# A change to a kernel

A Trainium2 kernel in Tile for eight cores. Each change is traced through the code before it is run; then its result is given, and at the end why.

## The inputs

From the reference program:

~~~python
D_MODEL = 1024
BATCH = 1
SEQ = 512
DEPTH = 2
GRID_W = 64
CTX_LEN = 256
N_MIXERS = 2
N_SSD_LAYERS = (DEPTH + 1) // 2
N_POOL_LAYERS = DEPTH // 2
EPS = 1e-6
SSD_D_INNER = 2 * D_MODEL
SSD_HEAD_DIM = 64
SSD_HEADS = SSD_D_INNER // SSD_HEAD_DIM
SSD_GROUPS = 8
SSD_HPG = SSD_HEADS // SSD_GROUPS
SSD_STATE = 128
SSD_CONV = 5
SSD_CHUNK = 128
SSD_BC_DIM = SSD_GROUPS * SSD_STATE
SSD_CONV_DIM = SSD_D_INNER + 2 * SSD_BC_DIM
SSD_IN_DIM = SSD_D_INNER + SSD_CONV_DIM + 2 * SSD_HEADS
POOL_WINDOWS = (2, 4, 8, 16)
POOL_GROUPS = len(POOL_WINDOWS)
POOL_GROUP_DIM = D_MODEL // POOL_GROUPS
PEER_HEADS = 8
PEER_NKEYS = 128
PEER_EXPERTS = PEER_NKEYS * PEER_NKEYS
PEER_DKEY = 256
PEER_HALF = PEER_DKEY // 2
PEER_TOPK = 16
PEER_BLOCK = 128
kernel_name = 'hybrid_ssd_pool_peer_dit'
~~~

The reference program's inputs, by name, type and shape, before any split over the cores:

~~~text
x: bfloat16 [1, 512, 1024]
c: bfloat16 [1, 1024]
ctx: bfloat16 [1, 256, 1024]
c_ctx: bfloat16 [1024]
mod_w: bfloat16 [2, 1024, 6144]
mod_b: bfloat16 [2, 6144]
norm_w: bfloat16 [2, 2, 1024]
ssd_in_w: bfloat16 [1, 1024, 6208]
ssd_conv_w: bfloat16 [1, 5, 4096]
ssd_conv_b: bfloat16 [1, 4096]
ssd_dt_bias: bfloat16 [1, 2, 32]
ssd_a_log: bfloat16 [1, 2, 32]
ssd_d: bfloat16 [1, 32]
ssd_norm_w: bfloat16 [1, 2048]
ssd_out_w: bfloat16 [1, 2048, 1024]
pool_w: bfloat16 [1, 4, 256, 256]
pool_scale: bfloat16 [1, 1024]
peer_q_w: bfloat16 [2, 1024, 2048]
peer_keys: bfloat16 [2, 8, 2, 128, 128]
peer_u: bfloat16 [2, 16384, 1024]
peer_v: bfloat16 [2, 16384, 1024]
final_norm_w: bfloat16 [1024]
~~~

## The kernel

This version passes the check below. Parts that the changes do not touch are left out, as marked.

~~~python
import numpy as np
import ml_dtypes
import concourse.bass as bass
from concourse import mybir
from contextlib import ExitStack
BF = mybir.dt.bfloat16
F32 = mybir.dt.float32
U32 = mybir.dt.uint32
I32 = mybir.dt.int32
AF = mybir.ActivationFunctionType
OP = mybir.AluOpType
AX = mybir.AxisListType
RG = [list(range(8))]
EPS = 1e-6
ds = bass.ds
NPB = ml_dtypes.bfloat16
RECTS = ((0, 1, 16), (1, 2, 8), (2, 4, 5), (4, 8, 3), (8, 16, 1))
NC = 54
def input_shard_spec():
    a = ("core_a", "core_b", "hbm")
    return {
        "peer_u": (None, a, None),
# ... lines 23 to 34 left out
def _consts():
# ... lines 36 to 48 left out
    iot = np.tile(np.repeat(127.0 - np.arange(128, dtype=np.float32), 16)[None], (128, 1))
    rank = np.tile(np.repeat(15.0 - np.arange(16, dtype=np.float32), 16)[None], (128, 1))
# ... lines 51 to 56 left out
    ci = np.tile(np.array(codes, np.int32)[None], (128, 1))
# ... lines 58 to 61 left out
        def win(n):
            m = np.zeros((n, n), np.float32)
            for t in range(n):
                a, b = max(t - lo, 0), min(t + hi + 1, n)
                m[t, a:b] = 1.0 / (b - a)
            return m
# ... lines 68 to 75 left out
def _body(tc, ins, outs, dbg=None):
    nc = tc.nc
    V, S, G, T, SY = nc.vector, nc.scalar, nc.gpsimd, nc.tensor, nc.sync
    if dbg is None:
        def _nodbg(*a):
            pass
# ... lines 82 to 96 left out
    with cp as cpool, wp as wpool, pp as psum:
        def mm_ps(shape=(128, 512), dt=F32, tag="mm", bufs=4):
            return psum.tile(list(shape), dt, name=tag, tag=tag, bufs=bufs)
        def tp_ps(shape, dt=BF):
            return psum.tile(list(shape), dt, name="tp", tag="tp", bufs=2)
        def sm_ps(shape, dt=F32):
            return psum.tile(list(shape), dt, name="sm", tag="sm", bufs=2)
        cb = cpool.tile([128, 256], BF, name="cb")
        identb = cb[:, 0:128]
        onesb = cb[:, 128:256]
        io = cpool.tile([128, 2304], BF, name="io")
        iot = io[:, 0:2048].rearrange("p (n t) -> p n t", t=16)
        rank = io[:, 2048:2304].rearrange("p (a k) -> p a k", k=16)
        ci = cpool.tile([128, 128 + NC], I32, name="ci")
        vc = cpool.tile([128, 128], F32, name="vc")
        vc2 = cpool.tile([128, 42], F32, name="vc2")
        selid = cpool.tile([128, 64], BF, name="selid")
        epst = cpool.tile([128, 2], F32, name="epst")
        V.memset(epst[:], EPS)
        mall0 = cpool.tile([128, 8, 32], F32, name="mall0")
        m0v = cpool.tile([128, 16, 2], F32, name="m0v")
        mrs = cpool.tile([128, 80], F32, name="mrs")
        xT = cpool.tile([128, 8, 64], F32, name="xT")
        gsn = cpool.tile([128, 2, 8], F32, name="gsn")
        def nw(l, n):
            return vc[:, (l * 2 + n) * 8:(l * 2 + n) * 8 + 8]
        def mcol(l, c):
            o = l * 48 + c * 8 - 16
            return mrs[:, o:o + 8]
        def rsqrt(pool, ap, scale, shape, tg):
            m_ = pool.tile(shape, F32, name="rq_m" + tg)
            S.activation(m_[:], ap, AF.Ln, bias=epst[0:shape[0], 0:1], scale=scale)
            rq[0] = S.activation(m_[:], m_[:], AF.Exp, scale=-0.5)
            return m_
        def table(after=None, name="natural_log_exp_and_others"):
            t_ = S.preload_act_table_set(name)
            if after is not None:
                tc.add_manual_dep(t_.ins, after.ins.name, nosync, reason="after the last use of the other table")
        UT = wpool.tile([128, 8, 2048], BF, name="UT")
        QW = wpool.tile([128, 2, 8, 256], BF, name="QW")
        KT = wpool.tile([128, 4, 128], BF, name="KT")
        NU = 12
# ... lines 139 to 143 left out
        def keep_warm(n, after, ps=None):
            w_ps = ps or mm_ps()
            for i in range(n):
                w_ = T.matmul(w_ps[:], lhsT=QW[:, 0, 0, 0:128], rhs=QW[:, 0, 0:2, :].rearrange("p a b -> p (a b)"), start=True, stop=True)
                if i == 0:
                    tc.add_manual_dep(w_.ins, after.ins.name, nosync, reason="fills a wait")
        W = {}
        nosync = mybir.DependencyInfo(mybir.DependencyClass.NoSync, mybir.DependencyReason.DATA)
        def load_v(l, gate):
            VW = W["pool"].tile([128, 16, 1024], BF, name="VW", tag="VW")
            W["V"] = VW
            vv = ins["peer_v"][l].rearrange("(e p) d -> p e d", p=128)
            V.tensor_copy(VW[0:1, :, 0:1].rearrange("p (a b) c -> p a (b c)", b=2)[:, :, 0:1], gate.unsqueeze(1).to_broadcast([1, 8, 1]))
            for j in range(8):
                d = (sdma if j else SY.dma_start)(out=VW[:, j * 2:(j + 1) * 2, :], in_=vv[:, j * 2:(j + 1) * 2, :])
                if j == 0:
                    behind[0] = d
        def sdma(**kw):
            d = SY.dma_start(**kw)
            tc.add_manual_dep(d.ins, behind[0].ins.name, nosync, reason="queued behind the exchange")
            return d
        def un_tile():
            return wpool.tile([128, 1024], BF, name="un", bufs=NU)
        def load_qk():
            kn = un_tile()
            sdma(out=kn[:, 0:512].rearrange("p (a c) -> p a c", a=4), in_=ins["peer_keys"].rearrange("l h k n c -> n (l h k) c"))
            kp = tp_ps([128, 4, 128])
            for i in range(4):
                T.transpose(kp[:, i, :], kn[:, i * 128:(i + 1) * 128], identb)
            S.copy(KT[:], kp[:])
            sdma(out=selid[:], in_=sd_d[ds(pid, 1), :, :].rearrange("o p t -> (o p) t"))
            qv = ins["peer_q_w"].rearrange("l (k p) n -> l p k n", p=128)
            for l in range(2):
                sdma(out=QW[:, l], in_=qv[l])
        def load_u(l, es, after=None, evs=(None, None)):
            uv = ins["peer_u"][l].rearrange("(e p) d -> p e d", p=128)
            for e in es:
# ... lines 181 to 183 left out
                for k in range(8):
                    t_ = T.transpose(up[:, k, :], un[:, k * 128:(k + 1) * 128], identb)
                    if k == 0 and after is not None:
                        tc.add_manual_dep(t_.ins, after.ins.name, nosync, reason="fills the gaps of the critical path")
                last_t[0] = t_
                act = e % 5 in (1, 4)
                c_ = (S.copy if act else V.tensor_copy)(UT[:, :, e * 128:(e + 1) * 128], up[:])
                if evs[act] is not None:
                    tc.add_manual_dep(c_.ins, evs[act].ins.name, nosync, reason="the critical path goes first")
        def tok_rstd(pool, tsl, n):
            sq = pool.tile([128, 8, 48], BF, name="sqg", tag="gs_", bufs=3)
            S.activation(sq[:, :, 0:n], xT[:, :, tsl], AF.Square)
            ss = sm_ps([64, 1])
            for k in range(8):
                T.matmul(ss[0:n, :], lhsT=sq[:, k, 0:n], rhs=onesb[:, 0:1], start=(k == 0), stop=(k == 7))
            return rsqrt(pool, ss[0:n, :], 1.0 / 1024, [n, 1], "t%d" % n)
        def gathered(pool, src, n, name):
            if n * 8 <= 128:
                dst = pool.tile([n * 8, 1024], BF, name=name, tag="gs_", bufs=3)
                o_, pat = dst[:], "R p f -> S (R p) f"
            else:
                dst = pool.tile([n, 8, 1024], BF, name=name, tag="gra")
                o_, pat = dst[:], "R p f -> S p R f"
            with tc.collective(replica_groups=RG, shared_outs=[o_], sems=1) as cc:
                inc = cc.remote_dma_broadcast_einops(o_, src, remote_sem=cc.sems[0], repeat=pat)
                cc.wait_inc(cc.sems[0], inc, acquire=[o_])
            return dst
        def rms_mod(l, pool, shift_c, fill):
            sq = pool.tile([128, 8, 64], BF, name="sq")
# ... lines 213 to 215 left out
            xg = pool.tile([128, 8, 64], F32, name="xg")
# ... lines 217 to 220 left out
            for k in range(8):
                s_mm = T.matmul(ss[:], lhsT=onesb, rhs=sq[:, k, :], start=(k == 0), stop=(k == 7))
            rstd = rsqrt(pool, ss[:], 1.0 / 1024, [128, 64], "a")
            if l:
                load_u(1, range(8, 11), after=anchor[0], evs=(lastx[0], rq[0]))
            rb = rstd[:].unsqueeze(1).to_broadcast([128, 4, 64])
            hb = pool.tile([128, 2, 4, 64], BF, name="hb")
# ... lines 228 to 231 left out
            if l == 0:
                load_u(0, range(6, 11), after=anchor[0], evs=(hb_i, rq[0]))
            fill(s_mm, (hb_i, rq[0]))
            if l:
                keep_warm(6, last_t[0])
            return hb
        with tc.sbuf_pool(name="ssd", bufs=1) as sp:
            cf = sp.tile([128, 528], F32, name="cf")
            identf, trif, ntrif, onesf = (cf[:, i * 128:(i + 1) * 128] for i in range(4))
            cb2 = sp.tile([128, 256], BF, name="cb2")
            mask2 = (cb2[:, 0:128], cb2[:, 128:256])
            ow = sp.tile([128, 2, 1024], BF, name="ow")
            hvr = sp.tile([1, 20], BF, name="hvr")
            dl = sp.tile([128, 8, 128], BF, name="dl")
            dr = sp.tile([128, 2, 4, 128], BF, name="dr")
            ee = sp.tile([128, 8, 512], BF, name="ee")
            dgd = sp.tile([128, 2, 128], BF, name="dgd")
            mw1 = sp.tile([128, 10240], BF, name="mw1")
            dts = sp.tile([128, 6, 8], F32, name="dts")
            dtw = sp.tile([128, 6, 8], F32, name="dtw")
            wu = sp.tile([128, 3, 6, 8], F32, name="wu")
            u2 = sp.tile([128, 8, 4], F32, name="u2")
            cx = sp.tile([128, 4, 512], BF, name="cx")
            cctx = sp.tile([128, 3, 256], BF, name="cctx")
            sz = sp.tile([128, 2, 512], BF, name="sz")
            xo = sp.tile([64, 1024], BF, name="xo")
            with tc.sbuf_pool(name="ssdb", bufs=1) as sb:
                iw = sb.tile([128, 8, 512], BF, name="iw")
                iwz = sp.tile([128, 8, 256], BF, name="iwz")
                iwd = sb.tile([128, 8, 64], BF, name="iwd")
                wv = ins["ssd_in_w"][0].rearrange("(k p) n -> p k n", p=128)
                hT = sp.tile([128, 8, 768], BF, name="hT")
                with tc.sbuf_pool(name="ssda", bufs=1) as sa:
                    xin = sa.tile([128, 6, 1024], BF, name="xin")
                    mw = sa.tile([128, 2048], BF, name="mw")
                    crow = sa.tile([128, 2], BF, name="crow")
                    vrow = sa.tile([128, 128], BF, name="vrow")
                    vrow2 = sa.tile([24, 128], BF, name="vrow2")
                    vrow3 = sp.tile([18, 128], BF, name="vrow3")
# ... lines 271 to 291 left out
                    ssq = sb.tile([128, 6], F32, name="ssq")
                    sqs = []
                    def sumsq(t):
                        sqd = sa.tile([128, 1024], BF, name="sqd", bufs=2)
                        if t not in (1, 4):
                            S.activation(sqd[:], xin[:, t], AF.Square, accum_out=ssq[:, t:t + 1])
                        else:
                            sq_i = V.scalar_tensor_tensor(out=sqd[:], in0=xin[:, t], scalar=1.0, in1=xin[:, t],
                                                   op0=OP.mult, op1=OP.mult, accum_out=ssq[:, t:t + 1])
                            sqs.append(sq_i)
                    for t in range(4):
                        sumsq(t)
                    scb = sp.tile([128, 2], BF, name="scb")
                    th_c = sa.tile([128, 2], F32, name="th_c")
# ... lines 306 to 312 left out
                    me = sp.tile([128, 16, 2], F32, name="me")
# ... lines 314 to 317 left out
                    tc.add_manual_dep(sqs[0].ins, me_i.ins.name, nosync, reason="order of arrival")
# ... lines 319 to 332 left out
                    gsx = sb.tile([128, 2, 8], F32, name="gsx")
                    for v in range(2):
                        gsx_i = V.scalar_tensor_tensor(out=gsx[:, v], in0=m0v[:, 8:16, v], scalar=1.0, in1=nw(0, 0), op0=OP.add, op1=OP.mult)
                    dg = sa.tile([128, 6, 128], BF, name="dg")
                    def normalizers(a, b):
                        rsx = rsqrt(sb, ssq[:, a:b], 1.0 / 1024, [128, b - a], "x%d" % a)
                        for t in range(a, b):
                            dg_i = V.tensor_scalar(dg[:, t], identb, rsx[:, t - a:t - a + 1], None, OP.mult)
                            if True:
                                tc.add_manual_dep(dg_i.ins, gsx_i.ins.name, nosync, reason="order of arrival")
                    normalizers(0, 4)
                    iwdt = sb.tile([128, 8, 2, 4], BF, name="iwdt")
                    first = lambda i_: tc.add_manual_dep(i_.ins, mr_i.ins.name, nosync, reason="Pool waits for the exchange first")
# ... lines 346 to 360 left out
                    def warm(n):
                        for i in range(n):
                            w_ = T.matmul(warm_ps[:], lhsT=mw[:, 0:128], rhs=mw[:, 256:768], start=True, stop=True)
                            if i == 0:
                                tc.add_manual_dep(w_.ins, me_mm.ins.name, nosync, reason="after the modulation vectors")
# ... lines 366 to 373 left out
                    for k in range(13):
# ... lines 375 to 391 left out
                        if k == 2:
                            for t in (4, 5):
                                sumsq(t)
                            tc.add_manual_dep(sqs[1].ins, ev_i.ins.name, nosync, reason="order of arrival")
# ... lines 396 to 413 left out
                        if kd >= 0:
                            for c in range(4, 6):
                                T.matmul(dtp[:, c, :], lhsT=hT[:, kd, c * 128:(c + 1) * 128], rhs=iwdt[:, kd].rearrange("p d h -> p (d h)"),
                                         start=False, stop=(kd == 7 and c == 5))
                            T.matmul(dp2[:, 0:256], lhsT=iw[:, kd, 256:384], rhs=hT[:, kd, 512:768], start=(kd == 0), stop=(kd == 7))
                    hv_ps = sm_ps([128, 18])
# ... lines 420 to 422 left out
                    hv = sp.tile([128, 18], F32, name="hv")
# ... lines 424 to 430 left out
                diag = sb.tile([128, 20, 128], BF, name="diag")
                for m in (2, 3, 0, 1):
                    dia_i = G.tensor_tensor(out=diag[:, m * 5:m * 5 + 5], in0=identb.unsqueeze(1).to_broadcast([128, 5, 128]),
                                    in1=(vc2[:, 4 + m:14:2] if m < 2 else vc2[:, 12 + m:24:2]).unsqueeze(2).to_broadcast([128, 5, 128]), op=OP.mult)
                    tc.add_manual_dep(dia_i.ins, iwdt_i.ins.name, nosync, reason="dt goes first")
                px = sb.tile([128, 4, 516], BF, name="px")
                pc = sb.tile([128, 3, 260], BF, name="pc")
# ... lines 438 to 442 left out
                G.memset(pc[:, :, 258:260], 0.0)
                S.copy(px[:, 2, 2:514], dp1[:])
                S.copy(pc[:, 2, 2:258], dp2[:, 0:256])
                def proj(m, ctxp=True):
                    p1 = mm_ps() if m else p0
                    for k in range(8 if m else 0):
                        T.matmul(p1[:], lhsT=iw[:, k, m * 128:(m + 1) * 128], rhs=hT[:, k, 0:512], start=(k == 0), stop=(k == 7))
                    S.copy(px[:, m, 2:514], p1[:])
                    if ctxp:
                        proj_ctx(m)
                def proj_ctx(m):
                    p2 = mm_ps()
                    for k in range(8):
                        T.matmul(p2[:, 0:256], lhsT=iw[:, k, m * 128:(m + 1) * 128], rhs=hT[:, k, 512:768], start=(k == 0), stop=(k == 7))
                    S.copy(pc[:, m, 2:258], p2[:, 0:256])
                def conv(m, on_ctx):
                    p3 = mm_ps()
                    n = 256 if on_ctx else 512
                    for k in range(5):
                        T.matmul(p3[:, 0:n], lhsT=diag[:, m * 5 + k, :], rhs=pc[:, m, k:k + n] if on_ctx else px[:, m, k:k + n],
                                 start=(k == 0), stop=(k == 4))
                    def silu():
                        S.activation(cctx[:, m, :] if on_ctx else cx[:, m, :], p3[:, 0:n], AF.Silu, bias=vc2[:, m:m + 1])
                    return silu
                e1 = sb.tile([128, 6, 8], F32, name="e1")
                ae = sb.tile([128, 8], F32, name="ae")
# ... lines 469 to 473 left out
                av = sb.tile([128, 6, 8], F32, name="av")
                V.scalar_tensor_tensor(out=av[:], in0=dts[:], scalar=-1.0, in1=ae[:].unsqueeze(1).to_broadcast([128, 6, 8]),
                                       op0=OP.mult, op1=OP.mult)
                lnd = sb.tile([128, 4, 8], F32, name="lnd")
# ... lines 478 to 481 left out
                mt = sd.tile([128, 4, 512], BF, name="mt")
                sin = sd.tile([128, 2, 4, 256], BF, name="sin")
                td = sd.tile([128, 2, 4, 256], BF, name="td")
                state = [None]
                def step(i):
# ... lines 487 to 494 left out
                    if i:
                        st = sd.tile([128, 512], F32, name="st", bufs=2)
# ... lines 497 to 504 left out
                    if i < 3:
                        S.copy(pair, src.rearrange("p (d q) -> p d q", d=2))
                def off(i):
                    o_ = mm_ps()
                    for d in range(2):
                        c = 3 - i if d else i
                        T.matmul(o_[:, d * 256:(d + 1) * 256], lhsT=cx[:, 3, c * 128:(c + 1) * 128], rhs=sin[:, d, c, :], start=True, stop=True)
                    V.tensor_tensor(out=td[:].rearrange("p d c q -> p (d c) q")[:, i:8 - i:7 - 2 * i, :].rearrange("p d (h q) -> p d h q", h=4),
                                    in0=o_[:].rearrange("p (d h q) -> p d h q", d=2, h=4),
                                    in1=u2[:, i:8 - i:7 - 2 * i, :].unsqueeze(3).to_broadcast([128, 2, 4, 64]), op=OP.mult)
                def gate(m, ks):
                    if ks[0] == 0:
                        zps[m] = mm_ps()
                    for k in ks:
                        T.matmul(zps[m][:], lhsT=iwz[:, k, m * 128:(m + 1) * 128], rhs=hT[:, k, 0:512], start=(k == 0), stop=(k == 7))
                def gate_out(m):
                    th = sp.tile([128, 512], F32, name="th", bufs=2)
                    S.activation(th[:], zps[m][:], AF.Tanh, scale=0.5)
                    G.tensor_scalar(th[:], th[:], 0.5, 0.5, OP.mult, OP.add)
                    V.tensor_tensor(out=sz[:, m, :], in0=zps[m][:], in1=th[:], op=OP.mult)
                zps = {}
                xw = sd.tile([128, 6, 2, 256], BF, name="xw")
                xt = sp.tile([128, 6, 3, 128], BF, name="xt")
                def tokens(c, dirs, eng):
                    src = cx[:, :, c * 128:(c + 1) * 128] if c < 4 else cctx[:, :, (c - 4) * 128:(c - 3) * 128]
                    tpx = tp_ps([128, 3, 128])
                    for m in range(3):
                        T.transpose(tpx[:, m, :], src[:, m, :], identb)
                    S.copy(xt[:, c], tpx[:])
                    nd = len(dirs)
                    eng.tensor_tensor(out=xw[:, c, dirs[0]:dirs[0] + nd].rearrange("p d (h q) -> p d h q", h=4),
                                      in0=xt[:, c, 0:2, :].rearrange("p a b -> p (a b)").rearrange("p (h q) -> p h q", h=4).unsqueeze(1).to_broadcast([128, nd, 4, 64]),
                                      in1=dtw[:, c, dirs[0] * 4:dirs[0] * 4 + nd * 4].rearrange("p (d h) -> p d h", d=nd).unsqueeze(3).to_broadcast([128, nd, 4, 64]),
                                      op=OP.mult)
                def decay(i):
                    r = i // 2 + (i % 2) * 4
                    d_ps = mm_ps()
                    T.matmul(d_ps[:], lhsT=dl[:, r, :], rhs=dr[:, r // 4].rearrange("p c l -> p (c l)"), start=True, stop=False)
                    T.matmul(d_ps[:], lhsT=identb, rhs=mask2[r // 4].unsqueeze(1).to_broadcast([128, 4, 128]), start=False, stop=True)
                    S.activation(ee[:, r, :], d_ps[:], AF.Exp)
                    if i % 2:
                        h = i // 2
                        G.tensor_tensor(out=ee[:, h], in0=ee[:, h], in1=ee[:, 4 + h], op=OP.add)
# ... lines 548 to 556 left out
                csb = sb.tile([128, 3, 6, 8], F32, name="csb")
# ... lines 558 to 560 left out
                csr = sb.tile([128, 2, 2, 4, 4], F32, name="csr")
# ... lines 562 to 583 left out
                rem = sb.tile([32, 2, 128], F32, name="rem")
                hi2 = sb.tile([32, 2, 128], BF, name="hi2")
                csp = sb.tile([96, 2, 128], BF, name="csp")
# ... lines 587 to 621 left out
                gt = sp.tile([128, 512], BF, name="gt")
                S.copy(gt[:], gt_ps[:])
                m2_ps = tp_ps([128, 80], F32)
                for f in range(80):
                    T.matmul(m2_ps[:, f:f + 1], lhsT=mw1[:, f * 128:(f + 1) * 128], rhs=scb[:, 0:1], start=True, stop=True)
                me1 = sp.tile([128, 80], F32, name="me1")
                V.tensor_copy(me1[:], m2_ps[:])
                mall1 = sp.tile([128, 8, 80], F32, name="mall1")
                with tc.collective(replica_groups=RG, shared_outs=[mall1[:]], sems=1) as cc:
                    (rv,) = cc.sems
                    inc = cc.remote_dma_broadcast_einops(mall1[:], me1[:], remote_sem=rv, repeat="R p f -> S p R f")
                    cc.wait_inc(rv, inc, acquire=[mall1[:]])
                step(2)
                decay(2)
                decay(3)
                off(0)
                step(3)
                decay(4)
                decay(5)
                off(1)
                gate(0, range(8))
                gate_out(0)
                decay(6)
                decay(7)
                for h in range(4):
                    V.tensor_tensor(out=mt[:, h], in0=ee[:, h], in1=gt[:], op=OP.mult)
                off(2)
                off(3)
                gate(1, range(8))
                gate_out(1)
                xo_ps = tp_ps([128, 8, 64])
                for k in range(8):
                    T.transpose(xo_ps[:, k, :], xo[:, k * 128:(k + 1) * 128], identb[0:64, 0:64])
                S.copy(xT[:], xo_ps[:])
                vt3 = tp_ps([128, 18])
                T.transpose(vt3[:], vrow3[:], identb[0:18, 0:18])
                V.tensor_copy(vc2[:, 24:42], vt3[:])
                dbg("cx", cx[:])
                y_pss = [sm_ps([128, 512]) for _ in range(2)]
                for j in range(2):
                    T.matmul(y_pss[j][:], lhsT=dgd[:, j], rhs=cx[:, j, :], start=True, stop=False)
                    for hh in range(2):
                        for c in range(4):
                            T.matmul(y_pss[j][hh * 64:hh * 64 + 64, c * 128:(c + 1) * 128], lhsT=xt[:, c, j, hh * 64:hh * 64 + 64],
                                     rhs=mt[:, 2 * j + hh, c * 128:(c + 1) * 128], start=False, stop=False)
                V.tensor_reduce(out=mrs[:], in_=mall1[:].rearrange("p r f -> p f r"), axis=AX.X, op=OP.add)
                V.tensor_tensor(out=mrs[:], in0=mrs[:], in1=vc[:, 48:128], op=OP.add)
                for l in range(2):
                    V.scalar_tensor_tensor(out=gsn[:, l], in0=mcol(l, 4), scalar=1.0, in1=nw(l, 1), op0=OP.add, op1=OP.mult)
                table()
                vb = sp.tile([128, 2, 512], BF, name="vb")
                vsq = sp.tile([128, 2, 512], BF, name="vsq")
                for j in range(2):
                    V.tensor_scalar(ow[:, j, :], ow[:, j, :], vc2[:, 24 + j:25 + j], None, OP.mult)
                for j in range(2):
                    for d, c in ((0, 0), (1, 3), (0, 1), (1, 2), (0, 2), (1, 1), (0, 3), (1, 0)):
                        T.matmul(y_pss[j][:, c * 128:(c + 1) * 128], lhsT=td[:, d, c, j * 128:(j + 1) * 128], rhs=identb,
                                 start=False, stop=(d == 1 and c == 0))
                    V.tensor_tensor(out=vb[:, j, :], in0=y_pss[j][:], in1=sz[:, j, :], op=OP.mult)
                    S.activation(vsq[:, j, :], vb[:, j, :], AF.Square)
                ms.close()
                dbg("vb", vb[:])
                mstk.close()
            with tc.sbuf_pool(name="ssdd", bufs=1, reuse_waits="tile") as sd:
                halves = (range(0, 4), range(4, 9))
                ys = [sd.tile([128, 8, len(h), 64], BF, name="ys%d" % h[0]) for h in halves]
                yr = sd.tile([128, 72, 64], BF, name="yr")
                yrs = [yr[:, 0:32].rearrange("p (r n) t -> p r n t", r=8), yr[:, 32:72].rearrange("p (r n) t -> p r n t", r=8)]
                with tc.collective(replica_groups=RG, shared_outs=[yr[:]], sems=2) as cc:
                    for i, h in enumerate(halves):
                        for n in h:
                            o_ps = mm_ps()
                            for j in range(2):
                                o_mm = T.matmul(o_ps[:], lhsT=onesb if n == 8 else ow[:, j, n * 128:(n + 1) * 128],
                                                rhs=vsq[:, j, :] if n == 8 else vb[:, j, :], start=(j == 0), stop=(j == 1))
                            o3 = o_ps[:].rearrange("p (s t) -> p s t", s=8)
                            yn = ys[i][:, :, n - h[0], :]
                            if n == 8:
                                S.copy(yn, o3)
                            elif n % 2:
                                V.tensor_scalar(yn, o3, mcol(0, 2)[:, n:n + 1], None, OP.mult)
                            else:
                                S.activation(yn, o3, AF.Copy, scale=mcol(0, 2)[:, n:n + 1])
                        inc = cc.remote_dma_broadcast_einops(yrs[i].rearrange("p r n t -> p r (n t)"), ys[i][:].rearrange("p s n t -> p s (n t)"),
                                                             remote_sem=cc.sems[i], rearrange="R P S F -> S P R F")
                        cc.wait_inc(cc.sems[i], inc, acquire=[yrs[i]])
                reds = []
                for i in range(2):
                    red = mm_ps()
                    n = len(halves[i]) * 64
                    for R in range(8):
                        r_mm = anchor[0] = T.matmul(red[:, 0:n], lhsT=identb, rhs=yrs[i][:, R].rearrange("p n t -> p (n t)"), start=(R == 0), stop=(R == 7))
                    reds.append(red)
                rs = rsqrt(sd, reds[1][:, 256:320], 1.0 / 2048, [128, 64], "y")
                yo = sd.tile([128, 8, 64], F32, name="yo")
                for i in range(2):
                    hs = slice(i * 4, i * 4 + 4)
                    V.tensor_tensor(out=yo[:, hs], in0=reds[i][:, 0:256].rearrange("p (n t) -> p n t", n=4),
                                    in1=rs[:].unsqueeze(1).to_broadcast([128, 4, 64]), op=OP.mult)
                    V.tensor_tensor(out=xT[:, hs], in0=xT[:, hs], in1=yo[:, hs], op=OP.add)
                dbg("xa0", xT[:])
        load_u(0, range(0, 6), after=o_mm)
        load_qk()
        stk = ExitStack()
        W["pool"] = stk.enter_context(tc.sbuf_pool(name="vw", bufs=1))
        sdma(out=io[:], in_=io_d[:, :])
        sdma(out=ci[:], in_=ci_d[:, :])
        NP = 4
        TP = 64 // NP
        def peer(l, fill, fill2, tail):
            with tc.sbuf_pool(name="peer%d" % l, bufs=1) as sp:
                hb = rms_mod(l, sp, 3, fill)
                dbg("hh%d" % l, hb[:].rearrange("p h k t -> p (h k) t"))
                ha = sp.tile([128, 2, 8, 4, 64], BF, name="ha", tag="ha")
                with tc.collective(replica_groups=RG, shared_outs=[ha[:]], sems=2) as cc:
                    for h in range(2):
                        inc = cc.remote_dma_broadcast_einops(ha[:, h].rearrange("p r k t -> p r (k t)"), hb[:, h].rearrange("p k t -> p (k t)"),
                                                             remote_sem=cc.sems[h], repeat="R p f -> S p R f")
                        cc.wait_inc(cc.sems[h], inc, acquire=[ha[:, h]])
                def hk(k):
                    return ha[:, k // 4, :, k % 4, :]
                load_v(l, ha[0:1, 1, 0, 0, 0:1])
                qT = sp.tile([128, 2, 512], BF, name="qT")
                qps = [mm_ps() for _ in range(2)]
                for h in range(2):
                    for half in range(2):
                        for k in range(h * 4, h * 4 + 4):
                            T.matmul(qps[half][:], lhsT=QW[:, l, k, half * 128:(half + 1) * 128], rhs=hk(k), start=(k == 0), stop=(k == 7))
                S.copy(qT[:, 0], qps[0][:])
                V.tensor_copy(qT[:, 1], qps[1][:])
                sc_ = sp.tile([128, 8, 128], F32, name="sc_")
                for half in range(2):
                    sps = mm_ps()
                    for tb in range(4):
                        T.matmul(sps[:, tb * 128:(tb + 1) * 128], lhsT=qT[:, half, tb * 128:(tb + 1) * 128], rhs=KT[:, l * 2 + half, :],
                                 start=True, stop=True)
                    V.scalar_tensor_tensor(out=sc_[:, half * 4:(half + 1) * 4, :].bitcast(I32),
                                           in0=sps[:].bitcast(I32).rearrange("p (a b) -> p a b", a=4), scalar=-128,
                                           in1=ci[:, 0:128].unsqueeze(1).to_broadcast([128, 4, 128]),
                                           op0=OP.bitwise_and, op1=OP.bitwise_or)
                tv = sp.tile([128, 8, 16], F32, name="tv")
                for s_ in range(8):
                    tmp = sp.tile([128, 128], F32, name="tmp", bufs=2)
                    V.max(out=tv[:, s_, 0:8], in_=sc_[:, s_, :])
                    V.match_replace(out=tmp[:], in_to_replace=tv[:, s_, 0:8], in_values=sc_[:, s_, :], imm_value=-3e38)
                    V.max(out=tv[:, s_, 8:16], in_=tmp[:])
                tic = sp.tile([128, 8, 16], I32, name="tic")
                V.tensor_scalar(tic[:], tv[:].bitcast(I32), 127, None, OP.bitwise_and)
                ce = sp.tile([128, 8, 16, 16], BF, name="ce", tag="o2", bufs=2)
                with tc.high_priority():
                    S.copy(ce[:], tic[:].unsqueeze(3).to_broadcast([128, 8, 16, 16]))
                cand = sp.tile([128, 4, NC], F32, name="cand")
                o = 0
                for a0, a1, nb in RECTS:
                    n = (a1 - a0) * nb
                    V.tensor_tensor(out=cand[:, :, o:o + n].rearrange("p q (a b) -> p q a b", b=nb),
                                    in0=tv[:, 0:4, a0:a1].unsqueeze(3).to_broadcast([128, 4, a1 - a0, nb]),
                                    in1=tv[:, 4:8, 0:nb].unsqueeze(2).to_broadcast([128, 4, a1 - a0, nb]), op=OP.add)
                    o += n
                V.scalar_tensor_tensor(out=cand[:].bitcast(I32), in0=cand[:].bitcast(I32), scalar=-256,
                                       in1=ci[:, 128:128 + NC].unsqueeze(1).to_broadcast([128, 4, NC]),
                                       op0=OP.bitwise_and, op1=OP.bitwise_or)
                top = sp.tile([128, 4, 16], F32, name="top")
                for q in range(4):
                    tmp2 = sp.tile([128, NC], F32, name="tmp2", bufs=2)
                    V.max(out=top[:, q, 0:8], in_=cand[:, q])
                    V.match_replace(out=tmp2[:], in_to_replace=top[:, q, 0:8], in_values=cand[:, q], imm_value=-3e38)
                    V.max(out=top[:, q, 8:16], in_=tmp2[:])
                pk = sp.tile([128, 4, 16, 3], BF, name="pk")
                ex = sp.tile([128, 4, 16], F32, name="ex")
                V.tensor_tensor(out=ex[:], in0=top[:], in1=top[:, :, 0:1].to_broadcast([128, 4, 16]), op=OP.subtract)
                with tc.high_priority():
                    S.activation(ex[:], ex[:], AF.Exp)
                pa = sp.tile([128, 2, 64], I32, name="pa")
                tb_ = top[:].rearrange("p a b -> p (a b)").bitcast(I32)
                V.tensor_scalar(pa[:, 0, :], tb_, 4, 15, OP.logical_shift_right, OP.bitwise_and)
                V.tensor_scalar(pa[:, 1, :], tb_, 15, None, OP.bitwise_and)
                pab = sp.tile([128, 8, 16], BF, name="pab")
                V.tensor_copy(pab[:], pa[:].rearrange("p w (q k) -> p (w q) k", k=16))
                eq = sp.tile([128, 8, 16, 16], BF, name="eq", tag="o1", bufs=2)
                V.tensor_tensor(out=eq[:], in0=pab[:].unsqueeze(2).to_broadcast([128, 8, 16, 16]),
                                in1=rank.unsqueeze(1).to_broadcast([128, 8, 16, 16]), op=OP.is_equal)
                V.tensor_tensor(out=eq[:], in0=eq[:], in1=ce[:], op=OP.mult)
                for m in (8, 4, 2):
                    V.tensor_tensor(out=eq[:, :, 0:m, :], in0=eq[:, :, 0:m, :], in1=eq[:, :, m:2 * m, :], op=OP.add)
                eqw = eq[:].rearrange("p (w q) a k -> p w q a k", w=2)
                for w in range(2):
                    V.tensor_tensor(out=pk[:, :, :, w], in0=eqw[:, w, :, 0, :], in1=eqw[:, w, :, 1, :], op=OP.add)
                zz = sp.tile([128, 4], F32, name="zz")
                V.tensor_reduce(out=zz[:], in_=ex[:], axis=AX.X, op=OP.add)
                V.reciprocal(out=zz[:], in_=zz[:])
                V.tensor_tensor(out=pk[:, :, :, 2], in0=ex[:], in1=zz[:].unsqueeze(2).to_broadcast([128, 4, 16]), op=OP.mult)
                pks = sp.tile([128, 8, 48], BF, name="pks")
                pr = sp.tile([128, 8, 48], BF, name="pr")
                V.tensor_copy(pks[:].rearrange("p (q d) f -> p q d f", d=2),
                              pk[:].rearrange("p q k w -> p q (k w)").unsqueeze(2).to_broadcast([128, 4, 2, 48]))
                with tc.collective(replica_groups=RG, shared_outs=[pr[:]], sems=1) as cc:
                    (rv,) = cc.sems
                    inc = cc.remote_dma_broadcast_einops(pr[:], pks[:], remote_sem=rv, rearrange="R P S F -> S P R F")
                    cc.wait_inc(rv, inc, acquire=[pr[:]])
                tk_ps = sm_ps([128, 3, 64])
                for w in range(3):
                    tk_mm = T.matmul(tk_ps[:, w, :], lhsT=pr[:].rearrange("p r (k w) -> p (r k) w", w=3)[:, :, w], rhs=selid[:], start=True, stop=True)
                tk = sp.tile([128, 3, 64], BF, name="tk")
                V.tensor_copy(tk[:], tk_ps[:])
                dbg("tk%d" % l, tk[:])
                if l == 0:
                    V.tensor_copy(W["pw"][0:1, 0, 0, 0:1], tk[0:1, 0, 0:1])
                    behind[0] = SY.dma_start(out=W["pw"][:], in_=ins["pool_w"][0].rearrange("g (a p) d -> p g a d", p=128))
                    sdma(out=pt2[:].rearrange("p a b -> p (a b)"), in_=pt2_d[ds(pid, 1), :, :].rearrange("o a b -> (o a) b"))
                    sdma(out=W["ptw"][:].rearrange("p a b c -> p (a b c)"), in_=pt_d[ds(pid, 1), :, :].rearrange("o a b -> (o a) b"))
                gra = sp.tile([128, NP, 8, 16, TP], BF, name="gra", tag="gra")
                grs = [gra[:, i] for i in range(NP)]
                with tc.collective(replica_groups=RG, shared_outs=[gra[:]], sems=NP) as cc:
                    g_mms = {}
                    for tb in range(NP):
                        o1 = sp.tile([128, 128, 16], BF, name="o1", bufs=2)
                        o2 = sp.tile([128, 128, 16], BF, name="o2", bufs=2)
                        tkc = lambda w: tk[:, w, tb * 16:(tb + 1) * 16].unsqueeze(1).to_broadcast([128, 128, 16])
                        o2_i = V.tensor_tensor(out=o2[:], in0=iot, in1=tkc(1), op=OP.is_equal)
                        if tb:
                            tc.add_manual_dep(o2_i.ins, o1_i.ins.name, nosync, reason="in order")
                        q_i = V.tensor_tensor(out=o1[:], in0=iot, in1=tkc(0), op=OP.is_equal)
                        if tb:
                            tc.add_manual_dep(q_i.ins, o1_i.ins.name, nosync, reason="in order")
                        o1_i = V.tensor_tensor(out=o1[:], in0=o1[:], in1=tkc(2), op=OP.mult)
                        gs = sp.tile([128, 128, TP], BF, name="gs_", bufs=3)
                        for i4 in range(4):
                            gp = tp_ps([128, 512], F32)
                            for i in range(4):
                                g_mm = T.matmul(gp[:, i * 128:(i + 1) * 128], lhsT=o2[:, :, i4 * 4 + i], rhs=o1[:, :, i4 * 4 + i], start=True, stop=True)
                                g_mms.setdefault(tb, g_mm)
                            S.copy(gs[:, :, i4 * 4:i4 * 4 + 4], gp[:].rearrange("p (t i) -> p i t", t=4))
                        inc = cc.remote_dma_broadcast_einops(grs[tb].rearrange("p r a t -> p r (a t)"),
                                                             gs[:].rearrange("p (s a) t -> p s (a t)", s=8),
                                                             remote_sem=cc.sems[tb], rearrange="R P S F -> S P R F")
                        cc.wait_inc(cc.sems[tb], inc, acquire=[grs[tb]])
                ga = sp.tile([128, 16, 512], BF, name="ga")
                for e in range(16):
                    ap_ = mm_ps()
                    for k in range(8):
                        a_mm = T.matmul(ap_[:], lhsT=UT[:, k, e * 128:(e + 1) * 128], rhs=hk(k), start=(k == 0), stop=(k == 7))
                        if e == 8 and k == 0:
                            tc.add_manual_dep(a_mm.ins, tk_mm.ins.name, nosync, reason="PE takes the selections first")
                        if e in (9, 10) and k == 7:
                            tc.add_manual_dep(g_mms[e - 9].ins, a_mm.ins.name, nosync, reason="fills the wait for the one-hots")
                    ga_i = S.activation(ga[:, e, :], ap_[:], AF.Gelu_apprx_tanh)
                table(ga_i)
                gav = ga[:].rearrange("p e (r t) -> p e r t", r=8)
                pdb = sp.tile([128, 8, 64], F32, name="pdb") if dbg.__name__ != "_nodbg" else None
                y_gap = {}
                ya = sp.tile([128, NP, 8, 8, TP], BF, name="ya", tag="ha")
                yrs = [ya[:, i] for i in range(NP)]
                ysps = {}
                def y_gates(tb):
                    tsl = slice(tb * TP, (tb + 1) * TP)
                    for e0, e1 in ((0, 8), (8, 16)) if tb else ((0, 8), (8, 14), (14, 16)):
                        es = slice(e0, e1)
                        y_gap["g"] = V.tensor_tensor(out=gav[:, es, :, tsl], in0=gav[:, es, :, tsl],
                                        in1=grs[tb].rearrange("p r a t -> p a r t")[:, es], op=OP.mult)
                    ysps[tb] = sp.tile([128, 8, 8, TP], BF, name="ysp", bufs=2)
                def y_half(tb, n0, between=None):
                    yp = mm_ps()
                    for n in range(4):
                        for e in range(16):
                            y_mm = T.matmul(yp[:, n * 128:(n + 1) * 128], lhsT=W["V"][:, e, (n0 + n) * 128:(n0 + n + 1) * 128],
                                            rhs=gav[:, e, :, tb * TP:(tb + 1) * TP], start=(e == 0), stop=(e == 15))
                            if e == 0:
                                y_gap[n] = y_mm
                        if n == 0 and between is not None:
                            between()
                    yv = yp[:].rearrange("p (n s t) -> p n s t", n=4, s=8)
                    yo_ = ysps[tb][:].rearrange("p s n t -> p n s t")[:, n0:n0 + 4]
                    if n0 and tb == NP - 1:
                        y_ev[0] = V.tensor_copy(yo_[:, 0:2], yv[:, 0:2])
                        y_ev[1] = S.copy(yo_[:, 2:4], yv[:, 2:4])
                    elif n0:
                        y_ev[0] = V.tensor_copy(yo_, yv)
                    else:
                        y_ev[1] = S.copy(yo_, yv)
                    y_ev[2] = y_mm
                def y_send(tbs):
                    with tc.collective(replica_groups=RG, shared_outs=[ya[:, tbs[0]:tbs[-1] + 1]], sems=len(tbs)) as cc:
                        for i, tb in enumerate(tbs):
                            if tb == 0:
                                y_gates(0)
                            if tb < NP - 1:
                                y_half(tb, 0)
                                y_gates(tb + 1)
                                y_half(tb, 4)
                                tc.add_manual_dep(y_ev[0].ins, y_gap["g"].ins.name, nosync, reason="the next part's gates go first")
                            inc = cc.remote_dma_broadcast_einops(yrs[tb].rearrange("p r n t -> p r (n t)"), ysps[tb][:].rearrange("p r n t -> p r (n t)"),
                                                                 remote_sem=cc.sems[i], rearrange="R P S F -> S P R F")
                            cc.wait_inc(cc.sems[i], inc, acquire=[yrs[tb]])
                def reduce_parts(tbs):
                    for tb in tbs:
                        tsl = slice(tb * TP, (tb + 1) * TP)
                        red = sm_ps([128, 8 * TP])
                        for R in range(8):
                            red_mm = T.matmul(red[:], lhsT=identb, rhs=yrs[tb][:, R].rearrange("p n t -> p (n t)"), start=(R == 0), stop=(R == 7))
                        if pdb is not None:
                            V.tensor_copy(pdb[:, :, tsl], red[:].rearrange("p (n t) -> p n t", n=8))
                        yo = sp.tile([128, 8, TP], F32, name="yop", bufs=2)
                        V.tensor_tensor(out=yo[:], in0=red[:].rearrange("p (n t) -> p n t", n=8),
                                        in1=mcol(l, 5).unsqueeze(2).to_broadcast([128, 8, TP]), op=OP.mult)
                        V.tensor_tensor(out=xT[:, :, tsl], in0=xT[:, :, tsl], in1=yo[:], op=OP.add)
                    return red_mm
                y_ev = [None] * 3
                y_send((0, 1, 2))
                y_half(3, 0)
                r_mm = reduce_parts((0, 1, 2))
                t_mm = []
                y_half(3, 4, between=lambda: t_mm.append(tail(0, slice(0, 3 * TP), 3 * TP, sp)))
                tc.add_manual_dep(y_gap[0].ins, r_mm.ins.name, nosync, reason="the reductions split the last part")
                tc.add_manual_dep(y_gap[2].ins, t_mm[0].ins.name, nosync, reason="and the group's tokens")
                y_send((3,))
                fill2(y_ev[2], (y_ev[0], y_ev[1]))
                r_mm = reduce_parts((3,))
                keep_warm(3, r_mm, None if l else tp_ps([128, 512], F32))
                tail(1, slice(3 * TP, 64), TP, sp)
                if pdb is not None:
                    dbg("p%d" % l, pdb[:])
                dbg("xb%d" % l, xT[:])
        ptw = W["pool"].tile([64, 4, 8, 64], BF, name="ptw")
        pt2 = W["pool"].tile([128, 4, 64], BF, name="pt2")
        pw = W["pool"].tile([128, 4, 2, 256], BF, name="pw")
        W["ptw"], W["pw"] = ptw, pw
        gsp = W["pool"].tile([128, 8], F32, name="gsp")
        gm = W["pool"].tile([128, 8], F32, name="gm")
        zalls = []
        yos = {}
        def pooled(part, sp):
            pps = mm_ps()
            for k in range(8):
                for R in range(1 if part else 8):
                    lhsT, rhs = (zalls[1], pt2[:, k // 2, :]) if part else (zalls[0][:, R], ptw[0:48, k // 2, R, :])
                    p_mm = T.matmul(pps[:, k * 64:(k + 1) * 64], lhsT=lhsT[:, k * 128:(k + 1) * 128], rhs=rhs, start=(R == 0), stop=(part == 1 or R == 7))
            yos[part] = sp.tile([128, 8, 64], F32, name="yoq", tag="o1", bufs=2)
            for h in range(2):
                hs = slice(h * 4, h * 4 + 4)
                V.tensor_tensor(out=yos[part][:, hs], in0=pps[:, h * 256:(h + 1) * 256].rearrange("p (k t) -> p k t", k=4),
                                in1=gm[:, hs].unsqueeze(2).to_broadcast([128, 4, 64]), op=OP.mult)
                if part:
                    add_pooled(1, h)
            return p_mm
        def add_pooled(part, h):
            hs = slice(h * 4, h * 4 + 4)
            lastx[0] = V.tensor_tensor(out=xT[:, hs], in0=xT[:, hs], in1=yos[part][:, hs], op=OP.add)
        def pool_tokens(grp, tsl, n, sp):
            if grp == 1:
                pooled(0, sp)
            if grp == 0:
                V.scalar_tensor_tensor(out=gsp[:], in0=mcol(1, 1), scalar=1.0, in1=nw(1, 0), op0=OP.add, op1=OP.mult)
                V.tensor_tensor(out=gm[:], in0=mcol(1, 2), in1=vc2[:, 34:42], op=OP.mult)
            xg = sp.tile([128, 8, 48], BF, name="xgg", tag="o2", bufs=2)
            V.tensor_tensor(out=xg[:, :, 0:n], in0=xT[:, :, tsl], in1=gsp[:].unsqueeze(2).to_broadcast([128, 8, n]), op=OP.mult)
            rt = tok_rstd(sp, tsl, n)
            if grp == 1:
                for h in range(2):
                    add_pooled(0, h)
            z = sp.tile([48, 1024], BF, name="z", tag="o1", bufs=2)
            for h in range(2):
                zp = mm_ps([64, 512])
                for g in range(2):
                    for a in range(2):
# ... lines 987 to 1001 left out
        def final_tokens(grp, tsl, n, sp):
            xg = sp.tile([128, 8, 48], BF, name="xgg", tag="o2", bufs=2)
            V.tensor_tensor(out=xg[:, :, 0:n], in0=xT[:, :, tsl], in1=vc2[:, 26:34].unsqueeze(2).to_broadcast([128, 8, n]), op=OP.mult)
            rt = tok_rstd(sp, tsl, n)
            fo = sp.tile([48, 1024], BF, name="fo", tag="o1", bufs=2)
# ... lines 1007 to 1023 left out
def kernel(tc, ins, outs):
    _body(tc, ins, outs)
~~~

## The check

Each version is built for the chip and then run in the instruction-level simulator with its race detector on. The run must end, and the outputs must be finite and agree with the reference within bounds. A version can fail by a data race, a semaphore race, a deadlock, NaN or inf, wrong values, a read of memory that it has not written, or a refusal by the build. The simulator fills memory that was never written with NaN and refuses most reads of bytes that still belong to an earlier tile. Tile gives a tile its slot at its first write; tiles of one tag take their slots in the order in which the code first writes them, while other ready work may be reordered; a deadlock over slots is found when the kernel is built.

## Change 1, to the kernel above

~~~diff
--- before.py
+++ after.py
@@ -750,11 +750,13 @@
                 S.copy(qT[:, 0], qps[0][:])
                 V.tensor_copy(qT[:, 1], qps[1][:])
                 sc_ = sp.tile([128, 8, 128], F32, name="sc_")
+                s_mm = None
                 for half in range(2):
                     sps = mm_ps()
                     for tb in range(4):
-                        T.matmul(sps[:, tb * 128:(tb + 1) * 128], lhsT=qT[:, half, tb * 128:(tb + 1) * 128], rhs=KT[:, l * 2 + half, :],
+                        mm_ = T.matmul(sps[:, tb * 128:(tb + 1) * 128], lhsT=qT[:, half, tb * 128:(tb + 1) * 128], rhs=KT[:, l * 2 + half, :],
                                  start=True, stop=True)
+                        s_mm = s_mm if tb else mm_
                     V.scalar_tensor_tensor(out=sc_[:, half * 4:(half + 1) * 4, :].bitcast(I32),
                                            in0=sps[:].bitcast(I32).rearrange("p (a b) -> p a b", a=4), scalar=-128,
                                            in1=ci[:, 0:128].unsqueeze(1).to_broadcast([128, 4, 128]),
@@ -857,14 +859,15 @@
                                                              remote_sem=cc.sems[tb], rearrange="R P S F -> S P R F")
                         cc.wait_inc(cc.sems[tb], inc, acquire=[grs[tb]])
                 ga = sp.tile([128, 16, 512], BF, name="ga")
+                fills = {(0, 2): s_mm, (9, 7): g_mms[0], (11, 1): g_mms[1]}
                 for e in range(16):
                     ap_ = mm_ps()
                     for k in range(8):
                         a_mm = T.matmul(ap_[:], lhsT=UT[:, k, e * 128:(e + 1) * 128], rhs=hk(k), start=(k == 0), stop=(k == 7))
                         if e == 8 and k == 0:
                             tc.add_manual_dep(a_mm.ins, tk_mm.ins.name, nosync, reason="PE takes the selections first")
-                        if e in (9, 10) and k == 7:
-                            tc.add_manual_dep(g_mms[e - 9].ins, a_mm.ins.name, nosync, reason="fills the wait for the one-hots")
+                        if (e, k) in fills:
+                            tc.add_manual_dep(fills[e, k].ins, a_mm.ins.name, nosync, reason="fills a wait")
                     ga_i = S.activation(ga[:, e, :], ap_[:], AF.Gelu_apprx_tanh)
                 table(ga_i)
                 gav = ga[:].rearrange("p e (r t) -> p e r t", r=8)
~~~

### Trace

1. The diff, in order.
 - Hunk 1: `s_mm = None` is new. The score matmul's return is kept as `mm_`, and `s_mm = s_mm if tb else mm_` keeps one of them. It touches `sps` (tag "mm", PSUM, four slots), `qT` and `KT`; shapes are unchanged.
 - Hunk 2: `fills = {(0, 2): s_mm, (9, 7): g_mms[0], (11, 1): g_mms[1]}` replaces the test `e in (9, 10) and k == 7`. It touches three NoSync edges on TensorE; no semaphore, shape or index changes.

2. Which matmul is `s_mm`? At half 0, tb 0 it is set to the first score matmul; tb 1, 2 and 3 keep it. At half 1, tb 0 it is overwritten, and tb 1 to 3 keep that. After the loop `s_mm` is the matmul into `sps[:, 0:128]` of half 1. That is the first write of the second `sps` tile, so it is the instruction at which that tile takes its slot.

3. Which way does an edge point? In `keep_warm`, `tc.add_manual_dep(w_.ins, after.ins.name, ...)` makes the filler come after `after`. So the first argument waits for the named one. `add_manual_dep(fills[e, k].ins, a_mm.ins.name, ...)` therefore puts the fill after the `a_mm` of that (e, k).
 - (9, 7): `g_mms[0]` follows the last matmul of e = 9, exactly the old edge.
 - (11, 1): `g_mms[1]` follows the second matmul of e = 11; before it was e = 10, k = 7.
 - (0, 2): the half 1 score matmul follows the third matmul of e = 0.

4. Do the two one-hot edges close a loop? `gp = tp_ps([128, 512], F32)` is of tag "tp" with two slots, freed by `S.copy(gs[...], gp...)`. The `ap_` tiles are of tag "mm" and are freed by the Gelu activation. An expert matmul at e = 11 needs `UT`, `hk(k)` and a "mm" slot. `g_mms` of tb 0 gates the parts that follow it in "tp". Expert matmuls from e = 8 wait for `tk_mm`, which needs the selections and not `gp`. No path leads from e = 11 back to `g_mms[1]`, so these two edges are harmless.

5. Does the edge at (0, 2) have a way out? The third matmul of e = 0 accumulates into `ap_` with `start=(k == 0)`, so it follows k = 0 and k = 1 of the same tile. The k = 0 matmul is the first write of that `ap_`. Its data operands, `UT` and `hk(0)`, do not involve the scores, so by data alone the edge could be satisfied.

6. What about the slots? `sps = mm_ps()` and `ap_ = mm_ps()` both use the default tag "mm" with `bufs=4`. In code order the "mm" tiles here are `qps[0]`, `qps[1]`, `sps` of half 0, `sps` of half 1, then `ap_` of e = 0. Between the last two, `tk_ps` is "sm" and `gp` is "tp", so they are adjacent in the tag. Tiles of one tag are first written in code order, so `ap_` of e = 0 cannot have its first write until `sps` of half 1 has had its own.
 - first write of `sps` half 1 = `s_mm`, which waits for `a_mm` (0, 2);
 - `a_mm` (0, 2) follows `a_mm` (0, 0), the first write of `ap_`;
 - `a_mm` (0, 0) must follow the first write of `sps` half 1.
 That is a closed cycle of three edges.

7. Could spare slots break it? Four slots hold at most four live tiles, and `qps` may well be free after the `qT` copies. Free space does not help: the order within the tag, not lack of a slot, holds `ap_` back. Had the edge named tb 1 of half 1, the tile would already own its slot; it names tb 0. The edge is met at the first call, l = 0, and again at l = 1.

8. Remaining places. `s_mm` in `peer` is a local name, distinct from the one inside `rms_mod`, and it is set before `fills` reads it. `g_mms` has keys 0 to 3 by then. No operand or byte count changes, so legality and space are as before. The omitted part of `load_u` does not bear on the cycle.

9. The only fault found is the cycle in step 6. It is certain on every schedule that keeps the tag's order, and the build's scheduling meets it before any simulated instruction. The forecast is a deadlock over slots.

Verdict before the run: it deadlocks (chance of passing: 5 in 100).

### Result

The version deadlocked.

~~~text
concourse.bass_interp.DeadlockException: Deadlock detected!
Core 0, ins I-1287, InstMatmult from kernel.py::757 deadlocked waiting for instruction I-1526, InstMatmult from kernel.py::866 to start in instruction I-1287
Core 0, ins I-1288, InstMatmult from kernel.py::757 deadlocked waiting for instruction I-1287, InstMatmult from kernel.py::757 to start in instruction I-1288
Core 0, ins I-1289, InstMatmult from kernel.py::757 deadlocked waiting for instruction I-1287, InstMatmult from kernel.py::757 to start in instruction I-1289
Core 0, ins I-1291, InstTensorScalarPtr from kernel.py::760 deadlocked waiting for instruction I-1288, InstMatmult from kernel.py::757 to complete in instruction I-1291
Core 0, ins I-1291, InstTensorScalarPtr from kernel.py::760 deadlocked waiting for instruction I-1289, InstMatmult from kernel.py::757 to complete in instruction I-1291
Core 0, ins I-1291, InstTensorScalarPtr from kernel.py::760 deadlocked waiting for instruction I-1290, Ins
~~~

## Trying a fix

Step 6 found this cycle. I-1287 (line 757) is `s_mm`; I-1526 (line 866) is the matmul at (0, 2). The message is cut at I-1290. The half 1 `sps` needs another tag than `ap_`; this keeps the new edge at its matmul.

~~~diff
--- before.py
+++ after.py
@@ -753,5 +753,5 @@
                 s_mm = None
                 for half in range(2):
-                    sps = mm_ps()
+                    sps = sm_ps([128, 512]) if half else mm_ps()
                     for tb in range(4):
                         mm_ = T.matmul(sps[:, tb * 128:(tb + 1) * 128], lhsT=qT[:, half, tb * 128:(tb + 1) * 128], rhs=KT[:, l * 2 + half, :],
~~~

With the half 1 scores in tag "sm", the first `ap_` follows only the half 0 `sps` in "mm", so the third expert matmul can start before `s_mm`. `sm_ps([128, 512])` is already used for `y_pss`, so no bank is added. The new neighbours in "sm" are the sum of squares before and `tk_ps` after, neither waiting on a later tile. A left-out edge or a fault hidden behind this one remains the main risk. Chance of passing: 87 in 100.

The patched version passed the check.

The run confirms that the patch cures the fault for the check, with all three edges kept; the patched version was not run on a chip. It gives up a "mm" slot for half 1 and takes one of the two "sm" slots instead. "needs another tag" is too strong: by the first-write rule, naming tb 1 would also open the cycle, untried. "the sum of squares before" guesses at the left-out line that makes `ss`.

## Why change 1 failed

The deciding rule is the page's stated one for Tile: tiles of one tag are first written in the order in which the code writes them. Before the change no edge made a score matmul wait for an expert matmul, so the second `sps` could always take its slot ahead of the `ap_` of e = 0, and the shared tag "mm" did no harm.

On a chip. The build stops while the instructions are being ordered, so no program exists and nothing reaches a chip.

The trace in hindsight. The forecast was right. Step 6 decided it, with step 2 naming the tb 0 matmul of half 1; the message agrees on tb 0, and that it is half 1 comes from the code. Of the cycle's three edges only the one to the expert matmul is printed.

The patched version supports step 4, as it keeps both one-hot edges, and step 5, as it keeps the edge at (0, 2) and passes once the tag differs. Step 7's repeat at l = 1 was not seen in the failing run, which had already stopped, and its tb 1 variant was not run.

To carry over. When a manual order edge makes an instruction wait for a later one, check whether the delayed instruction is the first write of its tile and whether the other instruction writes or reads a tile that comes later in the same tag; if both hold, the tag's first-write order closes a cycle even with slots free.
